# A change to a kernel

A Trainium2 kernel in Tile. Each change is traced through the code before it is run; then its result is given, and at the end why.

## The inputs

From the reference program:

~~~python
D_MODEL = 1024
BATCH = 1
SEQ = 256
DEPTH = 2
CHUNK = 64
EPS = 1e-6
POOL_WINDOWS = (2, 4, 8, 16)
POOL_GROUP = D_MODEL // 4
POOL_WIDTH = 4 * POOL_GROUP
SGU_LEN = 128
SGU_HEAD_DIM = 128
SGU_WIDTH = D_MODEL
SGU_HEADS = SGU_WIDTH // SGU_HEAD_DIM
GLA_HEADS = 4
GLA_KW = D_MODEL // 2
GLA_VW = D_MODEL
GLA_DK = GLA_KW // GLA_HEADS
GLA_DV = GLA_VW // GLA_HEADS
GLA_RANK = 16
GLA_TAU = 16.0
SB_HEAD_DIM = 128
SB_WIDTH = D_MODEL
SB_HEADS = SB_WIDTH // SB_HEAD_DIM
SB_QBLOCK = 128
EVEN_SIZES = (POOL_WIDTH, SGU_WIDTH, SGU_WIDTH, POOL_WIDTH + SGU_WIDTH)
ODD_SIZES = (GLA_KW, GLA_KW, GLA_VW, GLA_RANK, SB_WIDTH, SB_WIDTH, SB_WIDTH, GLA_VW + SB_WIDTH)
EVEN_IN = sum(EVEN_SIZES)
ODD_IN = sum(ODD_SIZES)
EVEN_MIX = POOL_WIDTH + SGU_WIDTH
ODD_MIX = GLA_VW + SB_WIDTH
N_EVEN = (DEPTH + 1) // 2
N_ODD = DEPTH // 2
DEPTH_2 = 1
HEAD_DIM = 64
ATTN_GROUPS = ((128, 1), (512, 4), (2048, 16))
N_GROUPS = len(ATTN_GROUPS)
ATTN_HEADS_PER_GROUP = 4
Q_BLOCK = 128
def setup_inputs(seed=0):
    out = dict(first_inputs(seed))
    for name, value in second_inputs(seed + 1).items():
        if name != "x":
            out[name + "_2"] = value
    return out
def setup_inputs(seed=0):
    import zlib
    import numpy as np
    out = dict(_drawn_inputs(seed))
    spreads = {}
    factors = {'pool_scale': 3.112,
     'sgu_norm_g': 7.547,
     'gla_gate_b': 7.145,
     'gla_norm_g': 6.054,
     'rwkv_k_k_2': 40.212,
     'rwkv_k_a_2': 3.747,
     'rwkv_ln_w_2': 4.226,
     'rwkv_ln_b_2': 4.034,
     'mix_post_norm_2': 4.131,
     'ffn_pre_norm_2': 12.21,
     'ffn_post_norm_2': 20.811,
     'ple_post_norm_2': 25.306}
    for name, (base, spread) in spreads.items():
        noise = np.random.default_rng([zlib.crc32(name.encode()), seed]).standard_normal(out[name].shape)
        drawn = base * np.exp(spread * noise) if base else spread * noise
        out[name] = __import__('jax').numpy.asarray(drawn.astype(out[name].dtype))
    for name, factor in factors.items():
        out[name] = (out[name] * factor).astype(out[name].dtype)
    return out
~~~

## The kernel

This version passes the check below. Parts that the changes do not touch are left out, as marked.

~~~python
import math
from contextlib import ExitStack, contextmanager
import numpy as np
import concourse.bass as bass
import concourse.tile as tile
from concourse import mybir
from concourse._compat import with_exitstack
F32 = mybir.dt.float32
F32R = mybir.dt.float32r
I32 = mybir.dt.int32
AF = mybir.ActivationFunctionType
ALU = mybir.AluOpType
PSUM = bass.MemoryType.PSUM
P = 128
T = 256
D = 1024
NK = D // P
CHUNK = 1024
# ... lines 19 to 25 stand in the diff
    ("pool_scale", 8), ("sgu_g", 8), ("gate_b", 4), ("gla_g", 8), ("final_g", 8),
    ("mix_pre", 8), ("mu_r", 4), ("mu_k", 4), ("mu_v", 4), ("mu_wa", 1), ("mu_g", 1),
    ("w0", 4), ("a0", 4), ("k_k", 4), ("k_a", 4), ("r_k", 4), ("ln_w", 4), ("ln_b", 4),
    ("mix_post", 8), ("ffn_pre", 8), ("ffn_post", 8),
]
VOFF = {}
_o = 0
for _n, _w in VECS:
    VOFF[_n] = (_o, _w)
    _o += _w
NVEC = _o
# ... lines 37 to 43 stand in the diff
for _g, _l in enumerate(CONSTS):
    _o = 0
    for _n, _w in _l:
        COFF[_n] = (_g, _o, _w)
        _o += _w
NCONST = [sum(w for _, w in l) for l in CONSTS]
def _names(prefix, n):
    return [prefix + str(i) for i in range(n)]
CHUNKS = sum((_names(p, n) for p, n in [
    ("ada0_", 24), ("ada1_", 24), ("even_v", 8), ("even_a", 8), ("even_u", 8), ("pool", 2),
    ("even_g", 16), ("even_o", 16), ("sq", 8), ("sk", 8), ("sv", 8), ("gq", 4), ("gk", 4), ("gv", 8),
    ("odd_g", 16), ("odd_o", 16), ("rr", 4), ("rk", 4), ("rv", 4), ("aq", 6), ("ak", 6), ("av", 6),
    ("gate", 16), ("attn_up", 2), ("rwkv_up", 4), ("w_out", 8), ("ff_in", 32), ("ff_out", 32),
    ("ple", 2), ("ple_g", 8),
]), [])
CIDX = {n: i for i, n in enumerate(CHUNKS)}
def _consts():
    p = np.arange(P)[:, None]
    f = np.arange(P)[None, :]
    z = {}
    z["ident"] = (p == f)
    z["ones"] = np.ones((P, P))
    z["negones"] = -np.ones((P, P))
    z["ntri"] = -(p >= f).astype(np.float64)
# ... lines 68 to 77 stand in the diff
        return [(d >= 0) & (d <= 128), (d >= 0) & (d % 4 == 0), (d >= 0) & (d % 16 == 0)]
    m1 = np.concatenate(valid(p + 128, np.arange(T)[None, :]), 1)
    z["attm"] = np.where(m1, 0.0, -1e30)
    inv = np.float32(10000.0) ** (-np.arange(0, 64, 2, dtype=np.float32) / np.float32(64))
    ang = np.arange(T, dtype=np.float32)[None, :] * inv.astype(np.float32)[np.arange(P) % 32][:, None]
    rope = np.concatenate([np.cos(ang), np.where(p % 64 < 32, -1.0, 1.0) * np.sin(ang)], 1)
    band = np.zeros((P, 4, 272))
    for g, w in enumerate((2, 4, 8, 16)):
        for a, t0, n, s0 in ((0, 0, 144, 0), (144, P, P, P)):
            d = t0 + np.arange(n)[None, :] - s0 - p
            count = np.minimum(t0 + np.arange(n) + 1, w)[None, :]
            band[:, g, a:a + n] = np.where((d >= 0) & (d < w), 1.0 / count, 0.0) - (d == 0)
    z["band"] = band.reshape(P, 4 * 272)
    z["glascan"] = np.tile((np.arange(T) % 64 != 0)[None, :], (P, 1))
    return [np.concatenate([np.asarray(z[n], np.float32).reshape(P, w) for n, w in l], 1)
            for l in CONSTS] + [rope.astype(np.float32)]
def _pack(inp):
    a = {k: np.asarray(v) for k, v in inp.items()}
    f32 = np.float32
    def col(v, w):
        v = v.reshape(-1)
        if v.size < w * P:
            v = np.concatenate([v, np.zeros(w * P - v.size, v.dtype)])
        return v.reshape(w, P).T
    mu = a["rwkv_mu_2"][0]
    vals = {
        "norm_g0": a["norm_g"][0], "norm_g1": a["norm_g"][1],
        "ada_b0": a["ada_b"][0], "ada_b1": a["ada_b"][1], "pool_scale": a["pool_scale"][0],
        "sgu_g": a["sgu_norm_g"][0], "gate_b": a["gla_gate_b"][0], "gla_g": a["gla_norm_g"][0],
        "final_g": a["final_g"], "mix_pre": a["mix_pre_norm_2"][0],
        "mu_r": mu[0:512], "mu_k": mu[512:1024], "mu_v": mu[1024:1536],
        "mu_wa": mu[1536:1600], "mu_g": mu[1600:1696],
        "w0": a["rwkv_w0_2"][0], "a0": a["rwkv_a0_2"][0], "k_k": a["rwkv_k_k_2"][0],
        "k_a": a["rwkv_k_a_2"][0], "r_k": a["rwkv_r_k_2"][0], "ln_w": a["rwkv_ln_w_2"][0],
        "ln_b": a["rwkv_ln_b_2"][0], "mix_post": a["mix_post_norm_2"][0],
        "ffn_pre": a["ffn_pre_norm_2"][0], "ffn_post": a["ffn_post_norm_2"][0],
    }
    vec = np.concatenate([col(vals[n], w) for n, w in VECS], 1)
    def rows(m, n):
        if m.shape[0] < n:
            m = np.concatenate([m, np.zeros((n - m.shape[0],) + m.shape[1:], m.dtype)])
        return m
    def kt(m):
        k = m.shape[0] // P
        return m.reshape(k, P, -1).transpose(1, 0, 2).reshape(P, -1)
    odd = a["odd_in_w"][0]
    win = a["w_in_2"][0]
    lora = np.concatenate([
        rows(np.concatenate([a["rwkv_w2_2"][0], a["rwkv_a2_2"][0]]), P),
        rows(a["rwkv_g2_2"][0], P),
    ], 1)
    mid = np.concatenate([kt(odd[:, 2048:2064]), kt(win[:, 3840:3904]), kt(win[:, 3904:4000])], 1)
    ch = {}
    def cols(name, m, n=P):
        for i in range(m.shape[1] // n):
            ch[name + str(i)] = kt(m[:, i * n:(i + 1) * n])
    def cols_k(name, m, n=P):
        r = CHUNK * P // n
        nb = m.shape[0] // r
        for i in range(m.shape[1] // n):
            for b in range(nb):
                ch[name + str(i * nb + b)] = kt(m[b * r:(b + 1) * r, i * n:(i + 1) * n])
    for l in range(2):
        for i in range(24):
            ch["ada%d_%d" % (l, i)] = a["ada_w"][l][:, i * P:(i + 1) * P].T
    ew = a["even_in_w"][0]
    cols_k("even_a", ew[:, 0:1024], T)
    cols("even_u", ew[:, 1024:2048])
    cols_k("even_v", ew[:, 2048:3072], 1024)
    cols("even_g", ew[:, 3072:5120])
# ... lines 148 to 173 left out
    wall = np.empty((len(CHUNKS), P, CHUNK), f32)
    for n, i in CIDX.items():
        wall[i] = ch[n]
    return {
        "wall": wall,
        "xt": kt(a["x"][0].T),
        "pt": kt(a["p_2"][0, 0].T),
# ... lines 181 to 196 left out
class Net:
    def __init__(self, ctx, tc, dram, out):
# ... lines 199 to 208 left out
        self.ps = pool("ps", 4, space=PSUM)
# ... lines 210 to 214 left out
        self.last = {}
# ... lines 216 to 218 left out
    def v(self, name, i=0, n=1, p0=0, p1=P):
        o, w = VOFF[name]
        return self.vec[p0:p1, o + i:o + i + n]
    def k(self, name):
        g, o, w = COFF[name]
        return self.cst[g][:, o:o + w]
# ... lines 225 to 227 left out
    def s1(self, name="s"):
        return self.s.tile([P, T], F32, tag="s", name=self.nm(name))
    def psum(self, n=512, name="ps"):
        return self.ps.tile([P, n], F32, tag="ps", name=self.nm(name))
    def pmisc(self, shape=(P, 512)):
        return self.pm.tile(list(shape), F32, tag="pm", name=self.nm("pm"))
    def m2(self, name="m", shape=(P, 512)):
        t = self.sp.tile([P, 512], F32, tag="m2", name=self.nm(name), bufs=28)
        return t if len(shape) == 2 else t.rearrange("p (a b) -> p a b", b=shape[-1])
    def b4(self, name="b", n=T):
        t = self.sp.tile([P, 1032], F32, tag="b4", name=self.nm(name), bufs=10)
        w = 1032 if n == P + 1 else 1024
        return t[:, 0:w].rearrange("p (a b) -> p a b", b=n)
    def tiny(self, n, dt=F32):
        return self.tp.tile([P, n], dt, tag="tiny%d" % n, name=self.nm("tn"))
    def mm(self, out, lhsT, rhs, start, stop):
        self.nc.tensor.matmul(out, lhsT, rhs, start=start, stop=stop)
    def o(self, ins):
        if self.pinned:
            self.tc.keep_in_program_order(ins)
        self.last[ins.ins.engine] = ins
    @contextmanager
    def behind(self):
        with ExitStack() as st:
            for ins in list(self.last.values()):
# ... lines 253 to 258 left out
    def tt(self, out, a, b, op=ALU.mult):
        self.o(self.nc.vector.tensor_tensor(out=out, in0=a, in1=b, op=op))
    def ts(self, out, a, s1, s2=None, op0=ALU.mult, op1=ALU.add):
# ... lines 262 to 267 left out
    def act(self, out, a, func=AF.Copy, **k):
        self.o(self.nc.scalar.activation(out=out, in_=a, func=func, **k))
    def dbg(self, name, ap):
        if DBG is not None and name in DBG:
# ... lines 272 to 293 left out
    def hl_tile(self, pool=None, tag="hl"):
        if pool == "m2":
            return self.sp.tile([P, 2, T], F32R, tag="m2", name=self.nm("mhl"), bufs=28)
# ... lines 297 to 302 left out
    def acc_T(self, acc, w, xs, m0, m1, k0=0, first=True, last=True):
        hi, lo = w
        n = len(xs)
        for k, x in enumerate(xs):
# ... lines 307 to 309 left out
            self.mm(acc, wl, x[:, 0, :], False, last and k == n - 1)
    def acc_tok(self, acc, w, xs, j, n0, n1, k0=0, first=True, last=True):
        hi, lo = w
        n = len(xs)
        js = slice(j * P, (j + 1) * P)
        for k, x in enumerate(xs):
# ... lines 316 to 318 left out
            self.mm(acc, x[:, 1, js], wh, False, last and k == n - 1)
    def gemm_T(self, prefix, n, xs, evac, first=0, order=None, pool=None):
        nb = len(xs) // NK
        order = order or list(range(nb))
        for i in range(first, first + n):
            acc = self.pmisc((P, T)) if pool is self.pm else self.psum(T, prefix)
            for b in order:
                w = self.weights(prefix + str(i * nb + b), NK)
                self.acc_T(acc, w, xs[b * NK:(b + 1) * NK], 0, P, first=b == order[0], last=b == order[-1])
            evac(i, acc)
            yield
    def lead(self, names, xs, evacs, pools=(None,) * 3):
        ws = [self.weights(n, NK, p) for n, p in zip(names, pools)]
        accs = [self.psum(T, n) for n in names]
        def rest():
            out = []
            for k, x in enumerate(xs):
                for w, acc in zip(ws, accs):
                    self.acc_T(acc, w, [x], 0, P, k0=k, first=k == 0, last=k == NK - 1)
# ... lines 338 to 342 left out
    def gemm_tok(self, prefix, n, xs, evac, first=0, pool=None):
        for i in range(first, first + n):
            accs = [self.pmisc((P, T)) if pool is self.pm else self.psum(T, prefix) for _ in range(2)]
            for b in range(2):
                w = self.weights(prefix + str(2 * i + b), 4)
                for j in range(2):
                    self.acc_tok(accs[j], w, xs[4 * b:4 * b + 4], j, 0, T, first=b == 0, last=b == 1)
# ... lines 350 to 353 left out
    def run(*gens):
        for g in gens:
            for _ in g:
                pass
    @staticmethod
    def mix(a, b, na=1, nb=1):
        live = [(a, na), (b, nb)]
        while live:
            for g, n in list(live):
                for _ in range(n):
# ... lines 364 to 369 left out
    def weave(a, b, num, den):
        n = 0
        for _ in a:
            n += num
            while n >= den:
                next(b, None)
                n -= den
            yield
        for _ in b:
            yield
    def rsqrt(self, src, n, mul, add, floor=None):
        x, y, t = self.tiny(n), self.tiny(n), self.tiny(n)
        if floor is None:
            self.ts(x, src, mul, add)
# ... lines 384 to 389 left out
        for _ in range(3):
            self.tt(t, y, y)
            self.tt(t, t, x)
            self.stt(y, t, 1.5, y, ALU.add, ALU.mult)
        return y
    def rsqrt_ln(self, src, mul=1.0 / D):
        x, y, t = self.tiny(2), self.tiny(2), self.tiny(2)
        self.act(t, src, AF.Ln, scale=mul, bias=self.eps)
        self.act(y, t, AF.Exp, scale=-0.5)
# ... lines 399 to 402 left out
        self.stt(y, t, 1.5, y, ALU.add, ALU.mult)
        return y
    def rsqrt_all(self, src, mul=1.0 / D):
        x, y, t = self.s1("nx"), self.s1("ny"), self.s1("nt")
        self.act(t, src, AF.Ln, scale=mul, bias=self.eps)
        self.act(y, t, AF.Exp, scale=-0.5)
# ... lines 409 to 412 left out
        self.stt(y, t, 1.5, y, ALU.add, ALU.mult)
        return y
    def all_sums(self, state):
        ps = self.pmisc((P, T))
# ... lines 417 to 420 left out
    def spread(self, y, n=2):
        diag = self.s1()
        for j in range(2):
            self.ts(diag[:, j * P:(j + 1) * P], self.k("ident"), y[:, j:j + 1])
        ps = self.pmisc((P, T))
        for j in range(2):
            js = slice(j * P, (j + 1) * P)
            self.mm(ps[:, js], self.k("ones"), diag[:, js], True, True)
        return ps
    def sq_add(self, state, src, scale=1.0):
        q = self.s1("sq")
        self.act(q, src, AF.Square, scale=scale)
        if state:
            s = self.s1("sqs")
            self.tt(s, state[0], q, ALU.add)
# ... lines 436 to 438 left out
    def col_sums(self, state):
        ps = self.pmisc((P, 2))
# ... lines 441 to 451 left out
    def ada_gate(self, l):
        self.tt(self.ada[:, l, 2, :], self.ada[:, l, 2, :], self.v("ada_b%d" % l, 16, 8), ALU.add)
# ... lines 454 to 458 left out
    def build(self):
# ... lines 460 to 474 left out
        self.x = [self.s1("x") for _ in range(NK)]
# ... lines 476 to 479 left out
        self.act(self.sc, cb, AF.Tanh, scale=0.5)
# ... lines 481 to 484 left out
        self.stt(self.sc, self.sc, 1.0, cb, ALU.add, ALU.mult)
        self.rbc = self.rsqrt_all(self.all_sums(state))
        for l in range(2):
            self.ts(self.b1[:, l, :], self.v("ada_b%d" % l, 8, 8), 1.0, None, op0=ALU.add)
# ... lines 489 to 492 left out
    def mod_consts(self, l, k, dst):
        self.stt(dst[:, 0:1], self.ada[:, l, 1, k:k + 1], self.b1[:, l, k:k + 1], self.v("norm_g%d" % l, k),
                 ALU.add, ALU.mult)
        self.tt(dst[:, 1:2], self.ada[:, l, 0, k:k + 1], self.v("ada_b%d" % l, k), ALU.add)
        return dst[:, 0:1], dst[:, 1:2]
    def modulate(self, l, k, x, rbc):
# ... lines 499 to 504 left out
        self.stt(t[:, 1, :], h, b, t[:, 0, :].bitcast(F32), ALU.add, ALU.subtract)
        return t
    def even(self):
# ... lines 508 to 511 left out
        vps = [self.psum(512) for _ in range(4)]
        hs = []
        for f in range(NK):
# ... lines 515 to 528 left out
            self.stt(t[:, 1, :], h, b, t[:, 0, :].bitcast(F32), ALU.add, ALU.subtract)
            hs.append(t)
            w = hi, lo
            for j in range(2):
                for half in range(2):
                    self.acc_tok(vps[2 * j + half], w, hs[f:f + 1], j, half * 512, half * 512 + 512,
                                 first=f == 0, last=f == NK - 1)
# ... lines 536 to 543 left out
        def spatial():
# ... lines 545 to 549 left out
            self.tt(s2, ss[:, 0:4:2], ss[:, 1:4:2], ALU.add)
            vr = self.rsqrt_ln(s2)
            vh = []
            for i in range(4):
                t = sp.tile([P, 512], F32, tag="vh", name=self.nm("vh"), bufs=4)
                self.act(t, vps[i], AF.Copy, scale=vr[:, i // 2:i // 2 + 1])
                vh.append(t)
            yield
            for h in range(8):
                ps = self.pmisc((P, 2, P))
# ... lines 560 to 563 left out
                self.stt(z.rearrange("p (n t) -> p n t", n=2), ps, self.v("sgu_g", h),
                         sbb[:, h:h + 1, :].to_broadcast([P, 2, P]), ALU.mult, ALU.add)
# ... lines 566 to 575 left out
        def means(g):
            ph[g] = []
            for m in range(2):
                ps = self.pmisc((P, T))
                ms = slice(m * P, (m + 1) * P)
# ... lines 581 to 586 left out
        def pooled(g):
            for m in range(2):
# ... lines 589 to 591 left out
                self.act(y, acc, AF.Copy, scale=self.v("pool_scale", 2 * g + m))
# ... lines 593 to 604 left out
        def prods():
            sg = spatial()
            for g, _ in enumerate(self.gemm_tok("even_a", 4, hs, ev_a, pool=self.pm)):
# ... lines 608 to 615 left out
            for i, _ in enumerate(self.gemm_T("even_u", 8, hs, ev_u)):
# ... lines 617 to 623 left out
            yield from self.gemm_T("even_g", 16, hs, ev_g)
            self.ada_gate(0)
            self.table("natural_log_exp_and_others")
            yield from self.gemm_T("even_o", 8, ys, ev_o)
        x1 = []
        state1 = []
        def ev_o(i, acc):
            t = self.s1("x1")
            self.stt(t, acc, self.ada[:, 0, 2, i:i + 1], self.x[i], ALU.mult, ALU.add)
# ... lines 633 to 639 left out
        self.run(self.weave(prods(), adas(), 1, 1))
# ... lines 641 to 645 left out
    def odd(self):
# ... lines 647 to 655 left out
        def ev_q(i, acc):
            t = self.s1("sq")
            self.act(t, acc, AF.Copy, scale=128.0 ** -0.5)
# ... lines 659 to 668 left out
        def heads(g):
            def one(h):
                yield from self.stick(qs[h], ks[h], [vs[g, j][:, (h % 2) * P:(h % 2 + 1) * P] for j in range(2)], od)
# ... lines 672 to 677 left out
        def proj(g):
            if g > 0:
                yield from self.gemm_T("sq", 2, hs, ev_q, first=2 * g)
            yield from self.gemm_T("sk", 2 if g else 1, hs, ev_k, first=2 * g if g else 1)
            yield from self.gemm_tok("sv", 1, hs, ev_v, first=g)
# ... lines 683 to 685 left out
        with self.behind():
            hs = rest()
# ... lines 688 to 690 left out
        gl = self.gla_in(hs)
# ... lines 692 to 700 left out
        def gates():
            yield from self.gemm_T("odd_g", 8, hs, ev_g, first=8)
        self.mix(self.gla(oc), gates(), 2, 1)
        self.mix(self.gemm_T("odd_g", 8, hs, ev_g), self.ada_gen(1, [(2, k) for k in range(NK)]), 1, 1)
# ... lines 705 to 713 left out
        def ev_o(i, acc):
            t = self.s1("x2")
            self.stt(t, acc, self.ada[:, 1, 2, i:i + 1], self.x[i], ALU.mult, ALU.add)
            u = self.hl_tile()
            self.act(u[:, 0, :], t, AF.Copy, scale=ug[:, i:i + 1])
# ... lines 719 to 722 left out
            self.act(q, t, AF.Square, scale=self.v("final_g", i))
            if s_b:
                s = self.s1("sqs2")
                self.tt(s, s_b[0], q, ALU.add)
# ... lines 727 to 744 left out
        ps = self.pmisc((P, 2))
        for j in range(2):
            self.mm(ps[:, j:j + 1], self.rbc[:, j * P:(j + 1) * P], self.k("ident")[:, 0:1], True, True)
# ... lines 748 to 751 left out
    def stick(self, q, k, v, out):
# ... lines 753 to 755 left out
        z = self.pmisc((P, L))
# ... lines 757 to 761 left out
        self.act(e, e, AF.Exp, scale=-1.0)
# ... lines 763 to 765 left out
        self.stt(n, z, 0.0, e, ALU.max, ALU.add)
# ... lines 767 to 775 left out
        o = self.pmisc((P, T))
# ... lines 777 to 787 left out
    def gla_in(self, hs):
# ... lines 789 to 793 left out
        gv = [sp.tile([P, 1024], F32, tag="gv", name=self.nm("gv"), bufs=2) for _ in range(2)]
        self.gl = gq, gk, gv
        acc = self.psum(T)
        self.acc_T(acc[0:16, :], self.weights_mid(0, 16), hs, 0, 16)
# ... lines 798 to 802 left out
        for i in range(NH):
# ... lines 804 to 806 left out
            self.ts(la[:, i, :], ps, b, 0.0, ALU.add, ALU.min)
            self.act(e[:, i, :], ps, AF.Abs, bias=b)
        yield
        ks = self.gemm_T("gk", 4, hs, lambda i, a: nc.vector.tensor_copy(gk[:, i, :], a))
        qs = self.gemm_T("gq", 4, hs, lambda i, a: self.act(gq[:, i, :], a, AF.Copy, scale=128.0 ** -0.5))
        for i in range(NH):
# ... lines 813 to 815 left out
            self.act(ei, ei, AF.Exp, scale=-1.0)
            self.act(ei, ei, AF.Ln, bias=1.0)
            self.tt(la[:, i, :], la[:, i, :], ei, ALU.subtract)
            nc.vector.tensor_tensor_scan(out=cum[:, i, :], data0=self.k("glascan"), data1=la[:, i, :],
                                         initial=0.0, op0=ALU.mult, op1=ALU.add)
            self.act(ei, cum[:, i, :], AF.Exp, scale=1.0 / 16)
            self.act(la[:, i, :], cum[:, i, :], AF.Exp, scale=-1.0 / 16)
# ... lines 823 to 827 left out
            self.tt(c4(cum[:, i, :]), c4(gk[:, i, :]), c4(ei)[:, :, 63:64].to_broadcast([P, 4, 64]))
        self.gl = gq, gk, gv, cum, e
        yield from self.gemm_tok("gv", 4, hs, lambda i, j, a: self.act(gv[j][:, i * T:(i + 1) * T], a))
    def gla(self, out):
# ... lines 832 to 835 left out
        last = ep.rearrange("p h (c t) -> p (h c) t", t=64)[:, :, 63:64]
        ket = [sp.tile([P, 512], F32, tag="ket", name=self.nm("ket"), bufs=2) for _ in range(2)]
        for j in range(2):
            ps = self.pmisc()
            for h in range(NH):
                nc.tensor.transpose(ps[:, h * P:(h + 1) * P], ke[:, h, j * P:(j + 1) * P], self.k("ident"))
            nc.vector.tensor_copy(ket[j], ps)
        att_ps = self.pmisc((P, 8, 64))
# ... lines 844 to 856 left out
        for h in range(NH):
            S = {}
            for c in range(3):
                j, q = c // 2, 64 * (c % 2)
                ps = self.pmisc((P, T))
# ... lines 862 to 865 left out
                else:
                    self.stt(s, S[c], last[:, 4 * h + c, :], ps, ALU.mult, ALU.add)
# ... lines 868 to 870 left out
            for u in range(2):
                o = self.pmisc((P, T))
                for j in range(2):
                    self.mm(o[:, j * P:(j + 1) * P], gv[j][:, h * T + u * P:h * T + (u + 1) * P],
                            att[:, 2 * h + j, :], True, False)
                    for c in range(max(1, 2 * j), 2 * j + 2):
                        cs = slice(64 * c, 64 * c + 64)
# ... lines 878 to 885 left out
            ps = self.pmisc((P, 2))
# ... lines 887 to 899 left out
    def block2(self):
# ... lines 901 to 916 left out
        def ev_gate(i, acc):
            t = self.s1("gt")
            self.tt(t, acc, self.rbc)
            self.act(t, t, AF.Tanh, scale=0.5)
            gates[i] = t
        fill = self.weave(self.attention(qkv, o_at), self.gemm_T("gate", 16, us, ev_gate), RA, RB)
        self.run(self.weave(self.rwkv(rw, o_rw), fill, RC, RD))
        ms, wa = [], None
        for i in range(8):
# ... lines 926 to 934 left out
            self.stt(a, gates[i], 1.0, pa, ALU.add, ALU.mult)
            b = self.s1("mb")
            self.stt(b, gates[8 + i], 1.0, pr, ALU.add, ALU.mult)
            self.tt(a, a, b, ALU.add)
            t = self.hl_tile()
            self.act(t[:, 0, :], a, AF.Copy, scale=0.5)
# ... lines 941 to 966 left out
        def mixed():
            bc = bcm
            for k in range(NK):
# ... lines 970 to 972 left out
                self.tt(h, t, self.h0[k], ALU.add)
                f = self.hl_tile()
                self.act(f[:, 0, :], h, AF.Copy, scale=self.v("ffn_pre", k))
# ... lines 976 to 988 left out
        self.run(self.weave(self.gemm_T("ff_in", 29, fs, ev_f, first=3), sums(), 1, 2))
# ... lines 990 to 1002 left out
        def after_ffn():
            for k in range(NK):
# ... lines 1005 to 1007 left out
                self.tt(h, t, h1[k], ALU.add)
# ... lines 1009 to 1015 left out
        def ev_p(i, j, acc):
            t = self.s1("pth")
            self.act(t, acc, AF.Tanh, scale=0.5)
            e = pe[j][:, i * T:(i + 1) * T]
            self.stt(e, t, 1.0, e, ALU.add, ALU.mult)
            self.act(t, e, AF.Square, scale=0.5, accum_out=ss[:, j, i:i + 1])
            self.tt(e, e, post[:, i * T:(i + 1) * T])
        ws = [[self.weights("ple_g%d" % (2 * i + b), 4, p) for b, p in enumerate(q)]
              for i, q in enumerate(((wx, wx), (wx, None)))]
        accs = [[self.psum(T, "ple_g") for _ in range(2)] for _ in range(2)]
# ... lines 1026 to 1031 left out
        with self.behind():
            for k, x in enumerate(after_ffn()):
                for i in range(2):
                    for j in range(2):
                        self.acc_tok(accs[i][j], ws[i][k // 4], [x], j, 0, T, k0=k % 4, first=k == 0,
                                     last=k == NK - 1)
# ... lines 1038 to 1042 left out
        def residual():
            for b in range(4):
                j, f = b % 2, b // 2
                ps = self.pmisc()
                for k in range(4):
                    nc.tensor.transpose(ps[:, k * P:(k + 1) * P], h2[4 * f + k][:, j * P:(j + 1) * P], self.k("ident"))
                self.act(h2t[j][:, 512 * f:512 * f + 512], ps)
                yield
        self.run(self.weave(self.gemm_tok("ple_g", 2, hhl, ev_p, first=2), residual(), 2, 1))
# ... lines 1052 to 1055 left out
        for f in range(2):
            for j in range(2):
                a = slice(512 * f, 512 * f + 512)
                o = h2t[j][:, a]
                self.stt(o, pe[j][:, a], r[:, j:j + 1], o, ALU.mult, ALU.add)
                (nc.sync if j else nc.scalar).dma_start(self.out_d[j * P:(j + 1) * P, a], o)
        st.close()
    def ple_in(self, fp):
        pt = fp.tile([P, 2, T], F32, tag="fhl", name="ptin")
        self.nc.sync.dma_start(pt, self.d["pt"].rearrange("p (k t) -> p k t", k=2))
        xs = [self.split(pt[:, k, :], fp, "fhl") for k in range(2)]
# ... lines 1067 to 1074 left out
    def rwkv_first(self):
        us = self.u_hl
        self.early = []
        for off, n in ((128, 64), (640, 96)):
            acc = self.psum(T)
            self.acc_T(acc[0:n, :], self.weights_mid(off, n), us, 0, n)
# ... lines 1081 to 1084 left out
    def rwkv_in(self, us, out):
# ... lines 1086 to 1089 left out
        def shifted(z, name, i, dst, n):
            d = self.s1("shd")
            j = VOFF[name][0] + i - o
            self.act(d[0:n], z[0:n, 1:T + 1], AF.Copy, scale=rest[0:n, j:j + 1])
            self.stt(dst, z[0:n, 0:T], self.v(name, i, p1=n), d[0:n], ALU.mult, ALU.add)
        def padded(acc, n):
            z = self.m2("shz")
# ... lines 1097 to 1104 left out
        for nme in "rkv":
            dst = self.b4("rw_" + nme)
# ... lines 1107 to 1109 left out
            if nme == "r":
                ev(0, self.early.pop(0))
                self.after_norm.close()
                yield from self.gemm_T("rr", 3, us, ev, first=1)
            else:
                yield from self.gemm_T("r" + nme, 4, us, ev)
    def rwkv_prep(self, x):
# ... lines 1117 to 1120 left out
        ident = self.k("ident")
        half = self.kp.tile([P, 16], F32, name="half")
        self.ts(half[:, 0:4], self.v("w0", 0, 4), 0.5)
        self.ts(half[:, 4:8], self.v("a0", 0, 4), 0.5)
        self.ts(half[:, 8:12], self.v("k_a", 0, 4), 0.5)
        self.ts(half[:, 12:16], self.v("k_a", 0, 4), -0.5, 1.0)
        wa, g = x["wa"], x["g"]
        self.act(wa[0:32, :], wa[0:32, :], AF.Tanh)
        tw, ta = self.b4("tw"), self.b4("ta")
        for i in range(4):
            fs = slice(i * P, (i + 1) * P)
            ps = self.pmisc((P, T))
            self.mm(ps, self.lora[0:32, 0, fs], wa[0:32, :], True, True)
            self.act(tw[:, i, :], ps, AF.Tanh, scale=0.5, bias=half[:, i:i + 1])
            ps = self.pmisc((P, T))
            self.mm(ps, self.lora[32:64, 0, fs], wa[32:64, :], True, True)
            self.act(ta[:, i, :], ps, AF.Tanh, scale=0.5, bias=half[:, 4 + i:5 + i])
        yield
        self.act(g[0:96, :], g[0:96, :], AF.Tanh, scale=0.5)
        self.ts(g[0:96, :], g[0:96, :], 0.5, 0.5)
        self.ts(tw, tw, 1.0, None, op0=ALU.add)
        L = self.b4("L", P + 1)
        nc.gpsimd.memset(L[:, :, 0:1], 0.0)
        for i in range(4):
            for c in range(2):
                nc.vector.tensor_tensor_scan(out=L[:, 2 * i + c, 1:P + 1], data0=self.k("ones"),
                                             data1=tw[:, i, c * P:(c + 1) * P], initial=0.0,
                                             op0=ALU.mult, op1=ALU.add)
        Em = self.b4("Em", P + 1)
        self.tt(Em, L, L[:, :, 64:65].to_broadcast([P, 8, P + 1]), ALU.subtract)
        Ep = L
        self.act(Ep, Em, AF.Exp, scale=-DECAY_C / 2)
        self.act(Em, Em, AF.Exp, scale=DECAY_C / 2)
        yield
        c8 = lambda t: t.rearrange("p i (c t) -> p (i c) t", c=2)
        kq = self.b4("kq")
        for i in range(4):
            self.act(kq[:, i, :], k[:, i, :], AF.Square, scale=self.v("k_k", i))
        cps = self.pmisc((P, 16))
        for c in range(2):
            for i in range(4):
                self.mm(cps[:, 8 * c + 2 * i:8 * c + 2 * i + 2], kq[:, i, c * P:(c + 1) * P], self.k("sel"),
                        True, True)
        rn = self.rsqrt(cps, 16, 1.0, 0.0, floor=1e-24)
        exf = kq.rearrange("p i t -> p (i t)")
        nc.vector.tensor_copy(exf.rearrange("p (a b) -> p a b", b=64), rn.unsqueeze(2).to_broadcast([P, 16, 64]))
        yield
        kk = self.b4("kk")
        for i in range(4):
            ps = self.pmisc((P, T))
            for c in range(2):
                nc.tensor.transpose(ps[:, c * P:(c + 1) * P], exf[:, c * 512 + i * P:c * 512 + (i + 1) * P], ident)
            self.stt(kk[:, i, :], k[:, i, :], self.v("k_k", i), ps)
        bv = self.b4("bv")
        for i in range(4):
            f = self.s1("fk")
            self.ts(f, ta[:, i, :], half[:, 8 + i:9 + i], half[:, 12 + i:13 + i])
            self.tt(k[:, i, :], k[:, i, :], f)
            self.stt(f, r[:, i, :], self.v("r_k", i), k[:, i, :])
            ps = self.pmisc((P, T))
            self.mm(ps, self.k("bd"), f, True, True)
            self.tt(bv[:, i, :], ps, v[:, i, :])
            yield
        R = self.b4("R")
        self.tt(c8(R), c8(r), Ep[:, :, 1:P + 1])
        yield
        self.ts(ta, ta, -0.5, -0.5)
        B = ta
        self.tt(B, ta, kk)
        self.tt(c8(B), c8(B), Em[:, :, 1:P + 1])
        yield
        A = kk
        self.tt(c8(A), c8(kk), Ep[:, :, 0:P])
        K = k
        self.tt(c8(K), c8(k), Em[:, :, 1:P + 1])
        fac = self.tiny(4)
        self.tt(fac, Ep[:, 0:8:2, P:P + 1].rearrange("p a b -> p (a b)"),
                Em[:, 1:8:2, 0:1].rearrange("p a b -> p (a b)"))
        def to_tok(src, c):
            ps = self.pmisc()
            for i in range(4):
                nc.tensor.transpose(ps[:, i * P:(i + 1) * P], src[:, i, c * P:(c + 1) * P], ident)
            t = self.m2("tok")
            self.act(t, ps)
            return t
        V = [to_tok(v, c) for c in range(2)]
        Bt, Kt = to_tok(B, 0), to_tok(K, 0)
        x["prep"] = A, R, B, K, V, Bt, Kt, bv, g, fac
        yield
    def rwkv(self, x, outs):
        sp, nc = self.sp, self.nc
        A, R, B, K, V, Bt, Kt, bv, g, fac = x["prep"]
        ident = self.k("ident")
        self.stage = "rwlev"
        bcast = lambda m: m.unsqueeze(1).to_broadcast([P, 4, P])
        strict = bcast(self.k("armask")[:, 0:P])
        causal = bcast(self.k("armask")[:, P:2 * P])
        def gram(X, Y, c, hh, mask):
            q, cs = slice(64 * hh, 64 * hh + 64), slice(c * P, (c + 1) * P)
            ps = self.pmisc((P, 4, P))
            for i in range(4):
                self.mm(ps[:, i, :], X[q, i, cs], Y[q, i, cs], True, True)
            t = self.m2("G", (P, 4, P))
# ... lines 1224 to 1231 stand in the diff
        for n, gr in enumerate(groups):
            G[gr] = gram(B, A, *gr, strict)
            nc.sync.dma_start(gd[n, 0:P * 512].rearrange("(p x) -> p x", x=512), G[gr].rearrange("p a b -> p (a b)"))
            yield
        src = gd.rearrange("n (b x) -> (n b) x", x=PITCH)[:, 0:16 * 512].rearrange("b (r i c) -> b r i c", i=4, c=P)
        for i in range(4):
            nc.sync.dma_start(bl[32 * i:32 * i + 32], src[:, :, i, 0:16])
        for _ in range(NY1):
            yield
        for t in range(1, 15):
            w = self.sp.tile([P, 56], F32, tag="fs", name=self.nm("fs"), bufs=2)
            w = w[:, 0:t * (15 - t)].rearrange("p (a b) -> p a b", a=t)
            shape = [P, t, 15 - t]
            self.tt(w, bl[:, 0:t, t:t + 1].to_broadcast(shape), bl[:, t:t + 1, t + 1:16].to_broadcast(shape))
            self.tt(bl[:, 0:t, t + 1:16], bl[:, 0:t, t + 1:16], w, ALU.add)
        self.tt(bl, bl, self.k("eye16").rearrange("p (a b) -> p a b", a=16), ALU.add)
# ... lines 1248 to 1293 stand in the diff
        heads = [(h, h // 2, h % 2, slice(64 * h, 64 * h + 64), slice(64 * (h % 2), 64 * (h % 2) + 64))
                 for h in range(8)]
        for c in range(2):
            cs = slice(c * P, (c + 1) * P)
            ak = [gram(K, A, c, hh, strict) for hh in range(2)]
            rb = [gram(B, R, c, hh, causal) for hh in range(2)]
            rk = [gram(K, R, c, hh, causal) for hh in range(2)]
            yield
            ps = self.pmisc()
            for h, i, hh, hs, q in heads:
                if c and hh == 0:
                    self.mm(ps[:, i * P:(i + 1) * P], A[:, i, cs], S0[:, i, :], True, False)
                self.mm(ps[:, hs], ak[hh][:, i, :], V[c][:, hs], c == 0, c == 0 or hh == 1)
            R0 = self.m2("R0")
            self.act(R0, ps)
# ... lines 1309 to 1315 stand in the diff
            ps = self.pmisc()
            for h, i, hh, hs, q in heads:
                if c and hh == 0:
                    self.mm(ps[:, i * P:(i + 1) * P], R[:, i, cs], S0[:, i, :], True, False)
                self.mm(ps[:, hs], rb[hh][:, i, :], U[:, hs], c == 0, False)
                self.mm(ps[:, hs], rk[hh][:, i, :], V[c][:, hs], False, c == 0 or hh == 1)
            if c == 0:
                pst = self.pmisc((P, 4, 64))
                for h, i, hh, hs, q in heads:
                    self.mm(pst[q, i, :], Bt[:, hs], U[:, hs], True, False)
                    self.mm(pst[q, i, :], Kt[:, hs], V[0][:, hs], False, True)
                S0 = self.m2("S0", (P, 4, P))
                nc.gpsimd.memset(S0, 0.0)
                for q in (0, 64):
                    qs = slice(q, q + 64)
                    self.tt(S0[qs, :, qs], pst[qs], fac[qs].unsqueeze(2).to_broadcast([64, 4, 64]))
            yield
            Y = self.m2("Y", (P, 8, 64))
            self.act(Y.rearrange("p h d -> p (h d)"), ps)
            mu = self.tiny(8)
            nc.vector.reduce_sum(out=mu, in_=Y, axis=mybir.AxisListType.X)
            self.ts(mu, mu, 1.0 / 64)
            self.tt(Y, Y, mu.unsqueeze(2).to_broadcast([P, 8, 64]), ALU.subtract)
            sq = self.m2("Ysq", (P, 8, 64))
            self.act(sq, Y, AF.Square)
            va = self.tiny(8)
            nc.vector.reduce_sum(out=va, in_=sq, axis=mybir.AxisListType.X)
            rs = self.rsqrt(va, 8, 1.0 / 64, GN_EPS)
            self.tt(Y, Y, rs.unsqueeze(2).to_broadcast([P, 8, 64]))
            ys.append(Y.rearrange("p h d -> p (h d)"))
            yield
        for i in range(4):
            ps = self.pmisc((P, T))
            for c in range(2):
                nc.tensor.transpose(ps[:, c * P:(c + 1) * P], ys[c][:, i * P:(i + 1) * P], ident)
            t = sp.tile([P, T], F32, tag="ot", name=self.nm("orw"), bufs=2)
            self.act(t, ps, AF.Identity, scale=self.v("ln_w", i), bias=self.v("ln_b", i))
            self.tt(t, t, bv[:, i, :], ALU.add)
            pg = self.pmisc((P, T))
            self.mm(pg, self.lora[0:96, 1, i * P:(i + 1) * P], g[0:96, :], True, True)
            self.tt(t, t, pg)
# ... lines 1357 to 1362 stand in the diff
        ident = self.k("ident")
        cr = self.s1("cosr")
        sr = self.s1("sinr")
        nc.scalar.dma_start(cr, self.d["rope"][:, 0:T])
        nc.scalar.dma_start(sr, self.d["rope"][:, T:2 * T])
        self.tt(cr, cr, self.rbc)
        self.tt(sr, sr, self.rbc)
        rot = {}
        def rope(pre):
            raw = {}
            def ev(i, acc):
                if i % 2 == 0:
                    raw[i // 2] = self.m2("raw", (P, 2, T))
                t = raw[i // 2]
                self.act(t[:, i % 2, :], acc)
                if i % 2:
                    sw = self.m2("swp", (P, 2, T))
                    for a in range(4):
                        b = a ^ 1
                        nc.gpsimd.dma_start(sw[32 * a:32 * a + 32], t[32 * b:32 * b + 32])
                    o = self.m2("rot", (P, 2, T))
                    bc = lambda m: m.unsqueeze(1).to_broadcast([P, 2, T])
                    self.tt(o, t, bc(cr))
                    self.tt(sw, sw, bc(sr))
                    self.tt(o, o, sw, ALU.add)
                    rot[pre, i // 2] = o
            yield from self.gemm_T(pre, 6, us, ev)
        yield from rope("aq")
        yield from rope("ak")
        va = [self.b4("va").rearrange("p a b -> p (a b)")[:, 0:768] for _ in range(2)]
        yield from self.gemm_tok("av", 3, us,
                                 lambda i, j, a: self.act(va[j][:, i * T:(i + 1) * T], a, AF.Copy,
                                                          scale=self.r_u[:, j:j + 1]))
        out["qkv"] = rot, va
    def attention(self, x, outs):
        sp, nc = self.sp, self.nc
        rot, va = x["qkv"]
        ident = self.k("ident")
        osb = []
        for j in range(2):
            n = P * (j + 1)
            o_ps = self.pmisc((P, T))
            rden = self.kp.tile([P, 4], F32, name=self.nm("rden"))
            for h in range(4):
                q = slice(64 * (h % 2), 64 * (h % 2) + 64)
                s = self.b4("sc").rearrange("p a b -> p (a b)")[:, 0:3 * n]
                mx = self.tiny(3)
                for g in range(3):
                    ps = self.pmisc((P, n))
                    self.mm(ps, rot["aq", g][q, h // 2, j * P:(j + 1) * P], rot["ak", g][q, h // 2, 0:n], True, True)
                    nc.vector.tensor_tensor_reduce(
                        out=s[:, g * n:(g + 1) * n], in0=ps, in1=self.k("attm")[:, g * T + T - n:(g + 1) * T],
                        scale=1.0, scalar=-3e38, op0=ALU.add, op1=ALU.max, accum_out=mx[:, g:g + 1])
                nb = self.tiny(1)
                nc.vector.reduce_max(out=nb, in_=mx, axis=mybir.AxisListType.X)
                self.ts(nb, nb, -0.125)
                den = self.tiny(1)
                self.act(s, s, AF.Exp, scale=0.125, bias=nb, accum_out=den)
                nc.vector.reciprocal(rden[:, h:h + 1], den)
                yield
                nblk = 3 * (j + 1)
                pts = []
                for b0 in range(0, nblk, 4):
                    nb_ = min(4, nblk - b0)
                    ps = self.pmisc((P, 4, P))
                    for b in range(nb_):
                        nc.tensor.transpose(ps[:, b, :], s[:, (b0 + b) * P:(b0 + b + 1) * P], ident)
                    pt = self.m2("aPT", (P, 4, P))
                    self.act(pt[:, 0:nb_, :], ps[:, 0:nb_, :])
                    pts += [pt[:, b, :] for b in range(nb_)]
# ... lines 1433 to 1438 left out
            self.tt(o, o_ps.rearrange("p (h d) -> p h d", h=4), rden.unsqueeze(2).to_broadcast([P, 4, 64]))
            osb.append(o.rearrange("p h d -> p (h d)"))
        for i in range(2):
            ps = self.pmisc((P, T))
            for j in range(2):
                nc.tensor.transpose(ps[:, j * P:(j + 1) * P], osb[j][:, i * P:(i + 1) * P], ident)
# ... lines 1445 to 1447 left out
            outs.append(self.split(t, "m2"))
# ... lines 1449 to 1452 left out
_INS = ["wall", "xt", "pt", "vec", "c", "ple_post", "gate_w", "lora", "mid", "sguw", "sgub", "cst0", "cst1", "cst2", "cst3", "rope"]
def kernel(**inputs):
    import concourse.bacc as _bacc
    import concourse.tile as _tile
    from concourse.bass_utils import run_bass_kernel_spmd as _run
# ... lines 1458 to 1460 left out
    for name in _INS:
        a = np.ascontiguousarray(packed[name])
        arrays[f"in_{name}_dram"] = a
        args.append(nc.dram_tensor(f"in_{name}_dram", a.shape, mybir.dt.from_np(a.dtype), kind="ExternalInput").ap())
# ... lines 1465 to 1469 left out
~~~

## The check

Each version is built for the chip and then run in the instruction-level simulator with its race detector on. The run must end, and the outputs must be finite and agree with the reference within bounds. A version can fail by a data race, a semaphore race, a deadlock, NaN or inf, wrong values, a read of memory that it has not written, or a refusal by the build. The simulator fills memory that was never written with NaN and refuses most reads of bytes that still belong to an earlier tile. Tile gives a tile its slot at its first write; tiles of one tag take their slots in the order in which the code first writes them, while other ready work may be reordered; a deadlock over slots is found when the kernel is built. The race detector takes semaphore waits and drains, with what follows from them, as order. Queue order serves between TensorE's matmuls and transposes, except in the row-tile case below; on another engine it does not order a compute instruction's write after an earlier compute instruction's read, whatever the distance. It also counts as data races, when nothing orders them, two engines on one PSUM bank and 32-partition quadrant, reads included; two matmuls from different row tiles of one tiling mode into one bank and quadrant; and two Pool instructions in which different Q7 cores both read or both write the same 16 partitions, the cores being counted from each operand's start partition. A wait on an engine's compute instruction covers its earlier compute instructions. Most reads of SBUF or PSUM bytes last written under another tensor's name are refused, padding included.

## Change 1, to the kernel above

~~~diff
--- before.py
+++ after.py
@@ -19,7 +19,6 @@
 EPS = 1e-6
 GN_EPS = 64e-5
 DECAY_C = math.exp(-0.5)
-LEVELS = (16, 32, 64)
 PITCH = 16 * 512 + 16
 VECS = [
     ("norm_g0", 8), ("norm_g1", 8), ("ada_b0", 24), ("ada_b1", 24),
@@ -37,7 +36,7 @@
 CONSTS = (
     [("ident", 128), ("ones", 128)],
     [("negones", 128), ("ntri", 128), ("glascan", 256), ("glamask", 512)],
-    [("bd", 128), ("sel", 2), ("armask", 256), ("blk", 8), ("eye16", 256), ("lev", 128 * len(LEVELS)), ("attm", 768)],
+    [("bd", 128), ("sel", 2), ("armask", 256), ("blk", 2), ("eye16", 256), ("attm", 768)],
     [("band", 4 * 272)],
 )
 COFF = {}
@@ -68,10 +67,8 @@
     z["bd"] = (p // 64 == f // 64)
     z["sel"] = (p // 64 == np.arange(2)[None, :])
     z["armask"] = np.concatenate([p < f, p <= f], 1)
-    z["blk"] = p // 16 == np.arange(8)[None, :]
+    z["blk"] = p % 32 // 16 == np.arange(2)[None, :]
     z["eye16"] = np.tile(np.eye(16).reshape(1, 256), (P, 1))
-    z["lev"] = np.concatenate(
-        [(p // (2 * b) == f // (2 * b)) & (p % (2 * b) >= b) & (f % (2 * b) < b) for b in LEVELS], 1)
     z["glamask"] = np.tile((p % 64) <= np.arange(64)[None, :], (1, 8))
     def valid(t, s):
         d = t - s
@@ -1224,8 +1221,9 @@
             self.tt(t, ps, mask)
             return t
         groups = [(c, hh) for c in range(2) for hh in range(2)]
-        lev = self.k("lev").rearrange("p (l n) -> p l n", l=len(LEVELS))
-        G, TT, TN = {}, {}, {}
+        G, TT = {}, [self.b4("TT", P) for _ in range(2)]
+        for t in TT:
+            nc.gpsimd.memset(t, 0.0)
         gd = self.dr.tile([4, 8 * PITCH], F32, name="gd")
         td = self.dr.tile([32, 16, 64], F32, name="td")
         bl = self.sp.tile([P, 16, 16], F32, name="bl")
@@ -1248,46 +1246,11 @@
         for i in range(4):
             nc.sync.dma_start(td[:, :, 16 * i:16 * i + 16], bl[32 * i:32 * i + 32])
         yield
-        tb = self.m2("tb", (P, 4, P))[:, :, 0:64]
+        tb = self.s1("tb").rearrange("p (g x) -> p g x", g=4)
         nc.sync.dma_start(tb, td.rearrange("(g b) r x -> (b r) g x", g=4))
         for _ in range(NY2):
             yield
-        for n, gr in enumerate(groups):
-            TT[gr] = self.m2("TT", (P, 4, P))
-            shape = [P, 4, 8, 16]
-            self.tt(TT[gr].rearrange("p i (b c) -> p i b c", c=16),
-                    tb[:, n, :].rearrange("p (i c) -> p i c", c=16).unsqueeze(2).to_broadcast(shape),
-                    self.k("blk").unsqueeze(1).unsqueeze(3).to_broadcast(shape))
-            ps = self.pmisc((P, 4, P))
-            for i in range(4):
-                nc.tensor.transpose(ps[:, i, :], TT[gr][:, i, :], ident)
-            TN[gr] = self.m2("TN", (P, 4, P))
-            self.act(TN[gr], ps)
-            yield
-        for l in range(len(LEVELS)):
-            last = l == len(LEVELS) - 1
-            p1s = {}
-            for gr in groups:
-                ps = self.pmisc((P, 4, P))
-                for i in range(4):
-                    self.mm(ps[:, i, :], G[gr][:, i, :], TN[gr][:, i, :], True, True)
-                p1s[gr] = self.m2("P1", (P, 4, P))
-                self.tt(p1s[gr], ps, bcast(lev[:, l, :]))
-                yield
-            for gr in groups:
-                p1 = p1s[gr]
-                pn = self.pmisc((P, 4, P))
-                if not last:
-                    for i in range(4):
-                        self.mm(pn[:, i, :], TT[gr][:, i, :], p1[:, i, :], True, True)
-                    self.tt(TN[gr], TN[gr], pn, ALU.add)
-                    pt = self.pmisc((P, 4, P))
-                else:
-                    pt = pn
-                for i in range(4):
-                    self.mm(pt[:, i, :], p1[:, i, :], TT[gr][:, i, :], True, True)
-                self.tt(TT[gr], TT[gr], pt, ALU.add)
-                yield
+        yield from self.weave(self.inverse(0, G, tb, TT[0]), self.inverse(1, G, tb, TT[1]), 1, 1)
         self.stage = "rwch"
         S0 = None
         ys = []
@@ -1309,7 +1272,7 @@
             yield
             ps = self.pmisc()
             for h, i, hh, hs, q in heads:
-                self.mm(ps[:, hs], TT[c, hh][:, i, :], R0[:, hs], True, True)
+                self.mm(ps[:, hs], TT[c][:, 4 * hh + i, :], R0[:, hs], True, True)
             U = self.m2("U")
             self.act(U, ps)
             yield
@@ -1357,6 +1320,68 @@
             self.dbg("orw_%d" % i, t)
             outs.append(self.split(t, "m2"))
             yield
+    def inverse(self, c, G, tb, full):
+        nc = self.nc
+        M = [(4 * hh + i, G[c, hh][:, i, :]) for i in range(4) for hh in range(2)]
+        half = self.k("blk")
+        tile_ = lambda n, w: self.s1(n)[:, 0:8 * w].rearrange("p (m c) -> p m c", m=8)
+        q = lambda b, n=32: slice(b, b + n)
+        tt, tn = tile_("tt", 32), tile_("tn", 32)
+        self.tt(tt.rearrange("p m (a c) -> p m a c", a=2),
+                tb[:, 2 * c:2 * c + 2, :].rearrange("p g (i c) -> p (g i) c", c=16).unsqueeze(2).to_broadcast([P, 8, 2, 16]),
+                half.unsqueeze(1).unsqueeze(3).to_broadcast([P, 8, 2, 16]))
+        flat = lambda t: t.rearrange("p m c -> p (m c)")
+        nc.vector.transpose(flat(tn), flat(tt))
+        yield
+        ps = self.pmisc((P, 8, 16))
+        for m, g in M:
+            for b in range(0, P, 32):
+                self.mm(ps[q(b), m, :], g[q(b), q(b)], tn[q(b), m, 0:16], True, True)
+        p1 = tile_("P1", 16)
+        self.act(p1, ps, AF.Copy, scale=half[:, 1:2])
+        yield
+        ps = self.pmisc((P, 8, 16))
+        for m, g in M:
+            for b in range(0, P, 32):
+                self.mm(ps[q(b), m, :], tt[q(b), m, :], p1[q(b), m, :], True, True)
+        self.tt(tn[:, :, 0:16], tn[:, :, 0:16], ps, ALU.add)
+        tt = tile_("tt", 32)
+        nc.vector.transpose(flat(tt), flat(tn))
+        yield
+        ps = self.pmisc((P, 8, 32))
+        for m, g in M:
+            for b in (0, 64):
+                self.mm(ps[q(b + 32), m, :], g[q(b), q(b + 32)], tn[q(b), m, :], True, True)
+        p1 = tile_("P1", 32)
+        self.act(p1[q(32)], ps[q(32)])
+        nc.vector.tensor_copy(p1[q(96)], ps[q(96)])
+        for b in range(0, P, 32):
+            self.act(full[q(b), :, q(b)], tt[q(b)])
+        yield
+        ps = self.pmisc((P, 8, 32))
+        for m, g in M:
+            self.mm(ps[q(32), m, :], tt[q(32), m, :], p1[q(32), m, :], True, True)
+            for b in (0, 64):
+                self.mm(ps[q(b), m, :], p1[q(b + 32), m, :], tt[q(b + 32), m, :], True, True)
+        off = tile_("off", 32)
+        nc.vector.tensor_copy(off[q(32)], ps[q(32)])
+        for b in (0, 64):
+            self.act(full[q(b), :, q(b + 32)], ps[q(b)])
+        yield
+        ps = self.pmisc((P, 8, 64))
+        for m, g in M:
+            o = ps[q(64, 64), m, :]
+            self.mm(o[:, 0:32], g[q(0), 64:P], tn[q(0), m, :], True, False)
+            self.mm(o[:, 0:32], g[q(32), 64:P], off[q(32), m, :], False, True)
+            self.mm(o[:, 32:64], g[q(32), 64:P], tn[q(32), m, :], True, True)
+        p1 = self.m2("P1", (P, 8, 64))
+        self.act(p1[64:P], ps[64:P])
+        yield
+        ps = self.pmisc((P, 8, 64))
+        for m, g in M:
+            self.mm(ps[0:64, m, :], p1[64:P, m, :], full[64:P, m, 64:P], True, True)
+        nc.vector.tensor_copy(full[0:64, :, 64:P], ps[0:64])
+        yield
     def attention_in(self, us, out):
         self.stage = "att"
         sp, nc = self.sp, self.nc
~~~

### Trace

1. The hunks in order.
- `LEVELS` is removed.
- `CONSTS`: `blk` shrinks from 8 to 2 columns and `lev` goes. `eye16` and `attm` move, and both are reached through `COFF`.
- `_consts`: `blk[p, a] = (p % 32 // 16 == a)`, width 2, matching `CONSTS`.
- `TT` becomes two `b4` tiles viewed [128, 8, 128], zeroed by `nc.gpsimd.memset`.
- `tb` moves from tag `m2` to tag `s`, viewed [128, 4, 64]. The level loop is replaced by two woven `inverse` generators.
- The `U` matmul reads `TT[c][:, 4 * hh + i, :]`.
- New `inverse`: tags `s`, `m2` and `pm`, DVE transposes, and matmuls on 32-partition tiles.

2. Slots. `b4` has `bufs=10`. Live from `prep` are A, R, B, K and `bv`, which is five. `L` and `Em` end at `fac`. The attention side holds two `va` and one `sc`. With two `TT` the count is 10, and `sc` cycles, so it fits at the limit on the printed lines. The size of pools `s` and `pm` is in left-out lines. Each `inverse` holds at most `tt`, `tn`, `P1` and `off`, while the removed block frees eight to twelve `m2` tiles. The removed waits were all tile dependencies that go with their tiles.

3. First writes. Both `TT` are written over columns 0:1024 by the memset before `inverse` touches them. `tb` is 4 × 64 = 256 columns, all filled by its DMA. `tt` is [128, 8, 32] = 256 columns, fully written by `self.tt`. The index `(g i)` over `tb[:, 2c:2c+2]` gives 4·hh + i, since group n = 2c + hh. That matches `M` and the `U` read. `tn` is fully written by the transpose, which on DVE transposes each 32×32 block in place, as wanted for eight blocks in four quadrants.

4. Are unwritten partitions read? Stage three writes `ps` at partitions 32:64 and 96:128 and reads only `ps[q(32)]` and `ps[q(96)]`. Stage four reads `p1[q(32)]` and `p1[q(96)]`, writes `ps` at 32:64, 0:32 and 64:96, and reads those three. `off` is written and read at `q(32)` only. Stage five writes and reads 64:128. Stage six writes and reads 0:64. Every read is covered.

5. Values. `tt` holds upper triangular blocks T, and `tn` holds their transposes. For b = 0, `g[q(0), q(0)]` transposed times `tn[.., 0:16]` gives rows 16:32 equal to G12ᵀ·T11ᵀ. The scale `half[:, 1:2]` zeroes rows 0:16. `tt` transposed times `p1` gives T22ᵀ·G12ᵀ·T11ᵀ in rows 16:32, added to the lower left of `tn`. Stage three forms P = G12ᵀ·T11ᵀ at 32 wide, and stage four forms Pᵀ·T22 = T11·G12·T22 for `full[q(b), :, q(b + 32)]` and its transpose `off` for the first half. Stage five uses TN = [[tn0, 0], [off, tn32]], so columns 0:32 need two terms and columns 32:64 one, as written. Stage six gives T11·G12·T22 into `full[0:64, :, 64:P]`. The algebra agrees with the removed loop.

6. Accumulation bits in stage five. Per m the order is `True, False`, then `False, True` on columns 0:32, then a fresh `start` on 32:64. The clearing start comes after the first group has closed, so no partial sum loses its bits.

7. Row tiles against bank and quadrant. The Trainium skill, "TensorE: Matmul & The Clock Gate", states that the row position follows the start partition of `lhsT` and `rhs` and the column position follows the output's start partition.
- Stages one and two: operands `q(b)`, output `q(b)`, so tiles (0,0), (32,32), (64,64), (96,96). Each quadrant has a single row tile across all m.
- Stage three: row 0 to quadrant 1, row 64 to quadrant 3. One row tile each.
- Stage four: row 32 to quadrant 1, row 32 to quadrant 0, row 96 to quadrant 2. One row tile each.
- Stage six: K = 64 from partition 64 to partitions 0:64 for every m. One row tile.

8. Stage five is different. `ps` is [128, 8, 64] fp32, 2048 bytes, one bank, and `o = ps[q(64, 64), m, :]` covers quadrants 2 and 3. For m = 0:
- `self.mm(o[:, 0:32], g[q(0), 64:P], tn[q(0), m, :], True, False)` has K = 32, M = 64, row tile 0.
- `self.mm(o[:, 0:32], g[q(32), 64:P], off[q(32), m, :], False, True)` has K = 32, M = 64, row tile 32, and the same bytes.
- The third matmul is row tile 32, and the first of the next trip (m = 4) is row tile 0 again.
Rows alternate 0, 32, 32, 0, 32, 32 through the last trip, m = 7, all in one tiling mode, one bank and two quadrants.

9. Does anything order them? Both are TensorE instructions issued back to back through `self.mm`, which is a bare `matmul` with no drain or wait. Tile gives two TensorE instructions queue order only, and the check does not accept queue order across row tiles. The second matmul waits on the DVE copy into `off`. That copy follows stage four's matmuls but not the first matmul of stage five, so it carries no order from it. From m = 4 on, no new input needs a wait. The Trainium skill, "PSUM — Partial Sum Buffer", states that different row tiles cannot use one bank at the same time, that software must synchronise them, and that such writes raised error 1004 at four or more columns. Here each has 32. The pair is unordered on every schedule.

10. Two engines on one bank. In stage three ScalarE reads quadrant 1 and DVE reads quadrant 3. In stage four DVE reads quadrant 1 and ScalarE reads 0 and 2. The quadrants are disjoint, and Tile serialises same-bank pairs within a tile as well.

11. Operand legality. All operands start at 0, 32, 64 or 96, and `lhsT` and `rhs` share their start partition in every matmul. The memsets target SBUF. The add into `tn` takes one PSUM input. The transposes are SBUF to SBUF on [128, 256] fp32, both multiples of 32. The skill lists 96 among the tile positions, though its XBUS note calls quadrant 3 unsupported for one stream, so a refusal at build stays possible and is not shown by the printed lines.

12. Weighing. Values, first writes and accumulation bits close. A slot deadlock at 10 of 10 `b4` slots or a build refusal would come earlier but is only possible. The row-tile conflict of steps 8 and 9 follows from printed lines and does not depend on the schedule. The forecast is a data race on the stage-five PSUM bank, between the `g[q(0), 64:P]` and `g[q(32), 64:P]` matmuls.

Verdict before the run: it fails with a data race (chance of passing: 6 in 100).

### Result

The version failed with a data race.

~~~text
PsumBankConflict: PSUM bank conflict (core 0): PE WRITE(rwlev_pm_1367_7486) and the earlier PE WRITE(rwlev_pm_1367_7486) both use PSUM bank 5, partitions 64-95, and nothing orders them: the earlier instruction is PE instruction #4456 and engine PE is only synchronized with PE instructions through #4431. PSUM collision: two Tensor Engine matmuls from different row tiles (stationary operands at SBUF partitions 0 and 32, tiling mode 32x64) write the same PSUM bank quadrant (partitions 64-127 and 64-127) without ordering. The PE array runs different row tiles of one tiling mode concurrently; on trn2 this is NRT error 1004 (PSUM_COLLISION) at 4 or more fp32 columns per matmul and silently wrong sums at 1-2 columns.
Prior Instruction I-7487 :  PE Matmult wait:S[DVE_49]>=745 out=[dt.float32@rwlev_pm_1367_7486_set+32768:[[512, 64], [1, 32]]] in=[dt.float32@rwlev_tn_1329_7137_set:[[256, 32], [1, 32]], dt.float32@rwlev_G_1269_6917_set+64:[[512, 32], [1, 64]]] start_tensor_calc=True stop_tensor_calc=False tile_size=(32, 64) tile_position=(0, 64) 
Current Instruction I-7488 :  PE Matmult wait:S[DVE_49]>=748 out=[dt.float32@rwlev_pm_1367_7486_set+32768:[[512, 64], [1, 32]]] in=[dt.float32@rwlev_off_1364_7453_set+8192:[[256, 32], [1, 32]], dt.float32@rwlev_G_1269_6917_set+16448:[[512, 32], [1, 64]]] start_tensor_calc=False stop_tensor_calc=True tile_size=(32, 64) tile_position=(32, 64) 
~~~

## Trying a fix

Steps 8 and 9 found this fault. I-7487 is the `g[q(0), 64:P]` matmul and I-7488 the `off` one, at positions (0, 64) and (32, 64). A repair needs one row tile: stage five contracts 64 rows at once against an assembled 64 by 64 factor.

~~~diff
--- before.py
+++ after.py
@@ -1364,6 +1364,9 @@
             for b in (0, 64):
                 self.mm(ps[q(b), m, :], p1[q(b + 32), m, :], tt[q(b + 32), m, :], True, True)
-        off = tile_("off", 32)
-        nc.vector.tensor_copy(off[q(32)], ps[q(32)])
+        off = self.m2("off", (P, 8, 64))
+        nc.gpsimd.memset(off[q(0), :, 32:64], 0.0)
+        self.act(off[q(0), :, 0:32], tn[q(0)])
+        self.act(off[q(32), :, 32:64], tn[q(32)])
+        nc.vector.tensor_copy(off[q(32), :, 0:32], ps[q(32)])
         for b in (0, 64):
             self.act(full[q(b), :, q(b + 32)], ps[q(b)])
@@ -1371,8 +1374,5 @@
         ps = self.pmisc((P, 8, 64))
         for m, g in M:
-            o = ps[q(64, 64), m, :]
-            self.mm(o[:, 0:32], g[q(0), 64:P], tn[q(0), m, :], True, False)
-            self.mm(o[:, 0:32], g[q(32), 64:P], off[q(32), m, :], False, True)
-            self.mm(o[:, 32:64], g[q(32), 64:P], tn[q(32), m, :], True, True)
+            self.mm(ps[q(64, 64), m, :], g[q(0, 64), 64:P], off[q(0, 64), m, :], True, True)
         p1 = self.m2("P1", (P, 8, 64))
         self.act(p1[64:P], ps[64:P])
~~~

Each `m` now has one matmul from partitions 0 to 63, so stage five keeps to one row tile. `off` is written on all four 32 by 32 quarters before it is read, and holds [[tn0, 0], [off, tn32]]. It takes one `m2` tile per generator, where the removed levels held far more, and frees one `s` tile. What remains is a fault later in the run, in stage six or the values, that the first one hid. Chance of passing: 85 in 100.

The patched version passed the check.

The run confirms that keeping stage five to one row tile for every `m` ends the reported conflict and that stage six and the values hold in the simulator; the patched version was not run on a chip. The patch cures the fault. It gives up the first matmul's freedom to start before the copy of T12ᵀ into `off`, and it multiplies a zero quarter. Two PSUM tiles, one per row tile, summed afterwards by an instruction that reads at most one of them from PSUM, would be another place to mend (not run). So "A repair needs one row tile" was too strict.

## Why change 1 failed

Queue order does not separate matmuls from different row tiles of one tiling mode that write one bank and quadrant. The check states this rule. The Trainium skill, "PSUM — Partial Sum Buffer", agrees and reports error 1004 from four columns upward, so that error is to be expected on a chip (not run). Before the change, the level loop contracted over all 128 partitions, so each product used the whole height of the array and had no second row tile.

The trace in hindsight. The forecast of the trace was right. Steps 8 and 9 decided it, and their finding holds. Only "on every schedule" in step 9, repeated in step 12, goes further than the printed lines: other TensorE work between two of these matmuls, followed by a wait that covers it, could order that pair. The message shows the pair unordered in the schedule that was built.

In step 2, `fac` is indeed the last printed use of `L` and `Em`, and "frees eight to twelve `m2` tiles" matches the removed loops: four `TT`, four `TN` and up to four `P1`, with `tb`, which moves to tag `s`, not counted. Step 1's "matmuls on 32-partition tiles" is loose, because stage six contracts over 64 partitions, as step 7 says.

Step 2 rested on left-out pool sizes and on unprinted releases for its count of 10. The version was built and simulated, which settles the slot doubt and the refusal doubt of step 11. The patched version keeps the matmuls of the other five stages, which supports steps 4, 5 and 7 in the simulator only.

To carry over. When matmuls take their operands from different start partitions, list the row tile, bank and quadrant of each. Two row tiles of one tiling mode must not write one bank and quadrant unless a wait or a drain orders them. Separate PSUM tiles, separate quadrants, or one matmul over the joined partitions avoid the conflict.
